# A change to a kernel

A Trainium2 kernel in raw Bass. Each change is traced through the code before it is run; then its result is given, and at the end why.

## The inputs

From the reference program:

~~~python
D_MODEL = 2048
BATCH = 1
SEQ = 256
DEPTH = 1
SB_HEADS = 8
SB_HEAD_DIM = 128
SB_WIDTH = SB_HEADS * SB_HEAD_DIM
MLA_HEADS = 8
MLA_NOPE_DIM = 128
MLA_ROPE_DIM = 64
MLA_V_DIM = 128
MLA_Q_RANK = 512
MLA_KV_RANK = 256
MLA_WIDTH = MLA_HEADS * MLA_V_DIM
MLA_QK_DIM = MLA_NOPE_DIM + MLA_ROPE_DIM
MIX_WIDTH = SB_WIDTH + MLA_WIDTH
ROPE_THETA = 10000.0
Q_BLOCK = 128
IN_PROJ_WIDTH = 3 * SB_WIDTH + MLA_Q_RANK + MLA_KV_RANK + MLA_ROPE_DIM
IN_SPLITS = [SB_WIDTH, 2 * SB_WIDTH, 3 * SB_WIDTH, 3 * SB_WIDTH + MLA_Q_RANK,
             3 * SB_WIDTH + MLA_Q_RANK + MLA_KV_RANK]
PEER_HEADS = 8
PEER_N_KEYS = 128
PEER_N_EXPERTS = PEER_N_KEYS * PEER_N_KEYS
PEER_QUERY_DIM = 256
PEER_HALF = PEER_QUERY_DIM // 2
PEER_TOPK = 16
PEER_CHUNK = 128
NORM_EPS = 1e-6
kernel_name = "hymba_sba_mla_peer_adaln_block"
_drawn_inputs = setup_inputs
def setup_inputs(seed: int = 0) -> dict:
    key = jax.random.key(seed)
    ks = jax.random.split(key, 24)
    f32 = jnp.float32
    D = D_MODEL
    def nrm(k, shape, scale):
        return jax.random.normal(k, shape, f32) * scale
    def gain(k, shape):
        return 1.0 + 0.02 * jax.random.normal(k, shape, f32)
    offset = jax.random.randint(ks[2], (BATCH, 1), 0, 1024, dtype=jnp.int32)
    positions = (offset + jnp.arange(SEQ, dtype=jnp.int32)[None, :]).astype(jnp.int32)
    return {
        "x": nrm(ks[0], (BATCH, SEQ, D), 1.0),
        "c": nrm(ks[1], (BATCH, D), 1.0),
        "positions": positions,
        "w_ada": nrm(ks[3], (DEPTH, D, 6 * D), D ** -0.5),
        "b_ada": nrm(ks[4], (DEPTH, 6 * D), 0.02),
        "norm1_g": gain(ks[5], (DEPTH, D)),
        "w_in": nrm(ks[6], (DEPTH, D, IN_PROJ_WIDTH), D ** -0.5),
        "mla_q_norm_g": gain(ks[7], (DEPTH, MLA_Q_RANK)),
        "w_uq": nrm(ks[8], (DEPTH, MLA_Q_RANK, MLA_HEADS * MLA_QK_DIM), MLA_Q_RANK ** -0.5),
        "mla_kv_norm_g": gain(ks[9], (DEPTH, MLA_KV_RANK)),
        "w_ukv": nrm(ks[10], (DEPTH, MLA_KV_RANK, MLA_HEADS * (MLA_NOPE_DIM + MLA_V_DIM)), MLA_KV_RANK ** -0.5),
        "out_norm_sba_g": gain(ks[11], (DEPTH, SB_WIDTH)),
        "out_norm_mla_g": gain(ks[12], (DEPTH, MLA_WIDTH)),
        "w_o": nrm(ks[13], (DEPTH, MIX_WIDTH, D), MIX_WIDTH ** -0.5),
        "norm2_g": gain(ks[14], (DEPTH, D)),
        "w_peer_q": nrm(ks[15], (DEPTH, D, PEER_HEADS * PEER_QUERY_DIM), D ** -0.5),
        "peer_keys1": nrm(ks[16], (DEPTH, PEER_HEADS, PEER_N_KEYS, PEER_HALF), PEER_HALF ** -0.5),
        "peer_keys2": nrm(ks[17], (DEPTH, PEER_HEADS, PEER_N_KEYS, PEER_HALF), PEER_HALF ** -0.5),
        "peer_u": nrm(ks[18], (DEPTH, PEER_N_EXPERTS, D), D ** -0.5),
        "peer_v": nrm(ks[19], (DEPTH, PEER_N_EXPERTS, D), PEER_HEADS ** -0.5),
        "final_norm_g": gain(ks[20], (D,)),
    }
def setup_inputs(seed=0):
    import zlib
    import numpy as np
    out = dict(_drawn_inputs(seed))
    spreads = {}
    factors = {'norm1_g': 3.943,
     'mla_q_norm_g': 8.0,
     'mla_kv_norm_g': 4.349,
     'out_norm_sba_g': 14.246,
     'out_norm_mla_g': 14.623,
     'norm2_g': 10.403,
     'final_norm_g': 8.47}
    for name, (base, spread) in spreads.items():
        noise = np.random.default_rng([zlib.crc32(name.encode()), seed]).standard_normal(out[name].shape)
        drawn = base * np.exp(spread * noise) if base else spread * noise
        out[name] = __import__('jax').numpy.asarray(drawn.astype(out[name].dtype))
    for name, factor in factors.items():
        out[name] = (out[name] * factor).astype(out[name].dtype)
    return out
~~~

## The kernel

This version passes the check below. Parts that the changes do not touch are left out, as marked.

~~~python
import math
from contextlib import ExitStack
import numpy as np
import concourse.bass as bass
from concourse import mybir
ALU = mybir.AluOpType
ACT = mybir.ActivationFunctionType
AX = mybir.AxisListType
F32 = mybir.dt.float32
F32R = mybir.dt.float32r
I32 = mybir.dt.int32
U32 = mybir.dt.uint32
P = 128
D = 2048
KC = D // P
T = 256
TT = T // P
H = 8
# ... lines 19 to 26 left out
QP = P // 4
KB = 1024
def build(nc, x, c, positions, w_ada, b_ada, norm1_g, w_in, mla_q_norm_g, w_uq, mla_kv_norm_g,
          w_ukv, out_norm_sba_g, out_norm_mla_g, w_o, norm2_g, w_peer_q, peer_keys1, peer_keys2,
          peer_u, peer_v, final_norm_g, out):
    ctx = ExitStack()
    nc_sem = lambda name: ctx.enter_context(nc.semaphore(name))
    BASE = 16512
    A, B, C, E = BASE, BASE + 128 * KB, BASE + 172 * KB, BASE + 196 * KB
# ... lines 36 to 43 left out
    ring = [at(f"ring{s}", A + 32 * KB * s, [P, 32 * KB // 4]) for s in range(3)]
# ... lines 45 to 83 left out
    acc4 = at("acc4", B + 40 * KB, [P, 2, 512])
# ... lines 85 to 135 left out
    ps = nc.alloc_psum_tensor("ps", [P, 8, 512], F32)
    x2_dram = nc.dram_tensor("x2_scratch", (P, TT * D), F32, kind="Internal").ap()
    g2_dram = nc.dram_tensor("g2_scratch", (1, D), F32, kind="Internal").ap()
    filled = [nc_sem(f"bank{b}_filled") for b in range(8)]
    emptied = [nc_sem(f"bank{b}_emptied") for b in range(8)]
# ... lines 141 to 153 left out
    def full(eng, name):
        b, o = unit[name]
        eng.wait_ge(filled[b], o + 1)
# ... lines 157 to 159 left out
    def copied(eng, name):
        b, o = unit[name]
        eng.wait_ge(emptied[b], o + 1)
    class Steps:
        def __init__(self, name):
            self.sem, self.n = nc_sem(name), 0
# ... lines 166 to 169 left out
        def wait(self, eng, n=None):
            eng.wait_ge(self.sem, self.n if n is None else n)
    vec_steps, act_steps, pool_steps = Steps("vector_steps"), Steps("scalar_steps"), Steps("gpsimd_steps")
    ada_view = w_ada[0].rearrange("(kc p) n -> p kc n", p=P)
    ring_loaded = [nc_sem(f"ring{s}_loaded") for s in range(3)]
    ring_loads = [[], [], []]
    ring_read = [[], [], []]
    item = {}
    ada_summed = nc_sem("ada_summed")
    ada_columns = nc_sem("ada_columns")
    def plan_load(name, slot, read_by, pieces=1):
        item[name] = (slot, len(ring_loads[slot]))
        ring_loads[slot].append((ring_loads[slot] or [0])[-1] + pieces)
        ring_read[slot].append(read_by)
    def load(eng, name, *pieces):
        slot, n = item[name]
        if n:
            eng.wait_ge(*ring_read[slot][n - 1])
        for dst, src in pieces:
            eng.dma_start(dst, src).then_inc(ring_loaded[slot], 16)
    def loaded(eng, name):
        slot, n = item[name]
        eng.wait_ge(ring_loaded[slot], 16 * ring_loads[slot][n])
        return ring[slot]
    def unit_read(name):
        return (filled[unit[name][0]], unit[name][1] + 1)
    KH = KC // 2
    HALVED = 8
    ada_part_loaded = [nc_sem(f"ada_part{a}_loaded") for a in range(2)]
    ada_half_summed = nc_sem("ada_half_summed")
    def ada_load(eng, k):
        slot = item[f"ada{k}"][0]
        load(eng, f"ada{k}", (ring[slot][:, :].rearrange("p (kc n) -> p kc n", kc=KC),
                              ada_view[:, :, 512 * k:512 * k + 512]))
    def ada_load_parts(eng, k, first=False, parts=(0, 1)):
        for a in parts:
            if not first:
                eng.wait_ge(*((ada_half_summed, k - HALVED), (ada_summed, k))[a])
            eng.dma_start(ring[2][:, 4096 * a:4096 * a + 4096].rearrange("p (kc n) -> p kc n", kc=KH),
                          ada_view[:, KH * a:KH * a + KH, 512 * k:512 * k + 512]).then_inc(ada_part_loaded[a], 16)
    def ada_sum(k, acc=acc, chunks=range(KC)):
        dve = nc.vector
        a = acc[:, k % 2, :]
        if k < HALVED:
            w = loaded(dve, f"ada{k}")[:, :].rearrange("p (kc n) -> p kc n", kc=KC)
        else:
            w = ring[2][:, :].rearrange("p (kc n) -> p kc n", kc=KC)
        if k >= 2 and 0 in chunks:
            dve.wait_ge(ada_columns, k - 1)
        for kc in chunks:
            if k >= HALVED and kc % KH == 0:
                dve.wait_ge(ada_part_loaded[kc // KH], 16 * (k - HALVED + 1))
            if kc == 0:
                ins = nc.vector.tensor_scalar(a, w[:, 0, :], cact[:, 0:1], None, ALU.mult)
            else:
                ins = nc.vector.scalar_tensor_tensor(out=a, in0=w[:, kc, :], scalar=cact[:, kc:kc + 1],
                                                     in1=a, op0=ALU.mult, op1=ALU.add)
            if k >= HALVED and kc == KH - 1:
                ins.then_inc(ada_half_summed, 1)
                dve.wait_ge(ada_half_summed, k - HALVED + 1)
            elif kc < KC - 1:
                vec_steps.add(ins)
                vec_steps.wait(dve)
        if kc == KC - 1:
            ins.then_inc(ada_summed, 1)
    def ada_cols(k, acc=acc):
        pe = nc.tensor
        pe.wait_ge(ada_summed, k + 1)
        for b in range(4):
            ins = nc.tensor.matmul(ps[:, 7, 4 * k + b:4 * k + b + 1], acc[:, k % 2, P * b:P * b + P],
                                   ones[:, 0:1], start=True, stop=True)
        ins.then_inc(ada_columns, 1)
    ada_bias = nc_sem("ada_bias_added")
    def ada_finish(part, count):
        nc.vector.wait_ge(ada_columns, 4 * (part + count))
# ... lines 245 to 252 left out
    win_view = w_in[0].rearrange("(kc p) n -> p kc n", p=P)
    def load_group(eng, name, view, col, width, kc):
        slot = item[name][0]
        load(eng, name, (ring[slot][:, 0:kc * width].rearrange("p (kc n) -> p kc n", kc=kc),
                         view[:, :, col:col + width]))
    const_ready, vec_loaded, x_loaded, pos_loaded = map(nc_sem, ("const_ready", "vec_loaded", "x_loaded", "pos_loaded"))
    silu_exp, silu_ready, mod1_ready, row_var, row_std, row_rstd = map(
        nc_sem, ("silu_exp", "silu_ready", "mod1_ready", "row_var", "row_std", "row_rstd"))
# ... lines 261 to 280 left out
    for n in range(4):
        plan_load(f"w_o{n}", n % 2, unit_read(f"w{n}_1"))
# ... lines 283 to 288 left out
    with nc.Block() as block:
        @block.sync
        def _(sp):
# ... lines 292 to 298 left out
            load_group(sp, name, win_view, col, width, KC)
# ... lines 300 to 330 left out
        def _(pe):
# ... lines 332 to 335 left out
            for k in range(8):
                ada_cols(k)
# ... lines 338 to 354 left out
        def _(dve):
# ... lines 356 to 366 left out
            for k in range(8):
                ada_sum(k)
                if k == 2:
                    dve.wait_ge(row_var, 1)
                    nc.vector.tensor_scalar(st[:, 2:4], st[:, 0:2], 1.0 / D, EPS, ALU.mult, ALU.add).then_inc(row_var, 1)
                    dve.wait_ge(row_std, 1)
                    nc.vector.reciprocal(st[:, 2:4], st[:, 2:4]).then_inc(row_rstd, 1)
            ada_finish(0, 2)
            dve.wait_ge(ada_bias, 1)
            nc.vector.scalar_tensor_tensor(out=a1c[:, :], in0=modc[:, SC1:SC1 + KC], scalar=1.0,
                                           in1=vcA[:, 0:KC], op0=ALU.add, op1=ALU.mult).then_inc(mod1_ready, 1)
    lat_ms, lat_var, lat_std, lat_rstd, lat_normed, kpad_ready, trig_arg, trig_ready, qpe_ready = map(
        nc_sem, ("lat_ms", "lat_var", "lat_std", "lat_rstd", "lat_normed", "kpad_ready", "trig_arg", "trig_ready", "qpe_ready"))
    wuq_view = w_uq[0].rearrange("(kc p) n -> p kc n", p=P)
    wukv_view = w_ukv[0].rearrange("(kc p) n -> p kc n", p=P)
    wo_view = w_o[0].rearrange("(kc p) n -> p kc n", p=P)
    wpq_view = w_peer_q[0].rearrange("(a b i) n -> a i b n", a=4, i=QP)
    def load_wpq(eng, n):
        w = ring[item[f"w_pq{n}"][0]][:, :].rearrange("p (b n) -> p b n", b=KC)
        load(eng, f"w_pq{n}", *((w[QP * a:QP * a + QP], wpq_view[a, :, :, 512 * n:512 * n + 512]) for a in range(4)))
    def group(eng, name, width, kc):
        return loaded(eng, name)[:, 0:kc * width].rearrange("p (kc n) -> p kc n", kc=kc)
    def contract(pe, name, half, lhs, rhs, kc):
        for k in range(kc):
            ins = nc.tensor.matmul(half, lhs(k), rhs(k), start=(k == 0), stop=(k == kc - 1))
        return ins
    with nc.Block() as block:
        @block.sync
        def _(sp):
            for name, col, width in IN_ITEMS[1:]:
                load_group(sp, name, win_view, col, width, KC)
            load_group(sp, "w_uq", wuq_view, 0, H * 192, QR // P)
# ... lines 399 to 405 stand in the diff
            for u in range(8):
                bank = take(pe, f"hT{u}")
                for k in range(2):
                    for t in range(TT):
                        ins = nc.tensor.transpose(bank[:, T * k + P * t:T * k + P * t + P],
                                                  xs[:, t, P * (2 * u + k):P * (2 * u + k) + P], ident[:, :])
                fill(ins, f"hT{u}")
            for u in range(8):
                copied(pe, f"hT{u}")
            ada_next = [8]
            for name, _, width in IN_ITEMS:
                w = group(pe, name, width, KC)
                for i in range(2):
                    bank = take(pe, f"{name}_{i}")
                    if name[0] in "cv":
                        ins = contract(pe, name, bank[:, 0:width], lambda k: hT[:, k, P * i:P * i + P],
                                       lambda k: w[:, k, :], KC)
                    else:
                        for b in range(2):
                            ins = contract(pe, name, bank[:, T * b:T * b + T],
                                           lambda k: w[:, k, P * (2 * i + b):P * (2 * i + b) + P],
                                           lambda k: hT[:, k, :], KC)
                    fill(ins, f"{name}_{i}")
                if name != "cq":
                    ada_cols(ada_next[0])
                    ada_next[0] += 1
            ada_cols(15)
            pe.wait_ge(lat_normed, TT)
# ... lines 434 to 462 left out
            wr = w.rearrange("p kc (h n) -> p kc h n", h=H)
# ... lines 464 to 476 left out
            wr = w.rearrange("p kc (h n) -> p kc h n", h=H)
# ... lines 478 to 552 left out
        def _(dve):
# ... lines 554 to 588 left out
            ada_sum(8)
            ada_sum(9)
# ... lines 591 to 610 left out
            for k in range(10, 16):
                ada_sum(k)
# ... lines 613 to 617 left out
                r1, r2 = (rt[:, k, :].rearrange("p (h n) -> p h n", h=H) for k in range(2))
                v.add(nc.vector.tensor_tensor(r1, bank[:, :, 0:HALF], cs, ALU.mult))
                step(nc.vector.tensor_tensor(r2, bank[:, :, HALF:ROPE], sn, ALU.mult))
                step(nc.vector.tensor_tensor(q[:, :, 0:HALF], r1, r2, ALU.subtract))
                v.add(nc.vector.tensor_tensor(r1, bank[:, :, HALF:ROPE], cs, ALU.mult))
                ins = nc.vector.tensor_tensor(r2, bank[:, :, 0:HALF], sn, ALU.mult)
                empty(ins, f"qpe{t}")
                copied(dve, f"qpe{t}")
                nc.vector.tensor_tensor(q[:, :, HALF:ROPE], r1, r2, ALU.add).then_inc(qpe_ready, 1)
                dve.wait_ge(qpe_ready, t + 1)
            ada_finish(2, 2)
    JOBS = 2 * H
    neg_abs, log_term, decay_ready, log_weight, weight_exp, weights_ready = map(
        nc_sem, ("neg_abs", "log_term", "decay_ready", "log_weight", "weight_exp", "weights_ready"))
    row_max, row_exp, probs_ready, squares_ready, squares_summed, x2_loaded = map(
        nc_sem, ("row_max", "row_exp", "probs_ready", "squares_ready", "squares_summed", "x2_loaded"))
    SCALED, DECAY, WEIGHT = 0, 1, 2
    PROB, PROBT = 0, 1
    def diagonals(ap):
        return ap.rearrange("p (b n) -> p b n", n=P)[:, 0:3:2, :]
    def steps(k, *stages):
        return [(s, k - lag) for lag, s in stages if 0 <= k - lag < JOBS]
    with nc.Block() as block:
        @block.sync
        def _(sp):
            for n in range(2):
                load_group(sp, f"w_o{n}", wo_view, 512 * n, 512, KC)
            full(sp, "z14")
# ... lines 646 to 652 stand in the diff
                h, bank = j // 2, take(pe, f"z{j}")
                if j % 2 == 0:
                    nc.tensor.matmul(bank[:, 0:T], sbk[:, h, 0:P], sbq[:, h, :], start=True, stop=True)
                    ins = nc.tensor.matmul(bank[:, T:T + P], sbk[:, h, P:T], sbq[:, h, P:T], start=True, stop=True)
                else:
                    for i in range(TT):
                        o = bank[:, P * i:P * i + P * (i + 1)]
                        nc.tensor.matmul(o, qnT[:, h, P * i:P * i + P], knT[:, h, 0:P * (i + 1)], start=True, stop=False)
                        ins = nc.tensor.matmul(o, qpeT[:, h // 2, P * i:P * i + P], kpeT[:, h % 2, 0:P * (i + 1)],
                                               start=False, stop=True)
                fill(ins, f"z{j}")
            def middle(j):
                k, bank = (j // 2) % 2, take(pe, f"r{j}")
                if j % 2 == 0:
                    pe.wait_ge(decay_ready, j // 2 + 1)
                    d = za[k][:, DECAY, :]
                    nc.tensor.matmul(bank[:, 0:T], tri[:, :], d[:, 0:T], start=True, stop=False)
                    nc.tensor.matmul(bank[:, P:T], ones[:, :], d[:, T:T + P], start=False, stop=True)
                    ins = nc.tensor.matmul(bank[:, T:T + P], tri[:, :], d[:, T:T + P], start=True, stop=True)
                else:
                    pe.wait_ge(probs_ready, j // 2 + 1)
                    for b in range(3):
                        ins = nc.tensor.transpose(bank[:, P * b:P * b + P], ma[k][:, PROB, P * b:P * b + P], ident[:, :])
                fill(ins, f"r{j}")
            def values(j):
                h, k = j // 2, (j // 2) % 2
                if j % 2 == 0:
                    pe.wait_ge(weights_ready, h + 1)
                    w, val = za[k][:, WEIGHT, :], sbv
                else:
                    copied(pe, f"r{j}")
                    w, val = ma[k][:, PROBT, :], vm
                bank = take(pe, f"o{j}")
                nc.tensor.matmul(bank[:, 0:T], val[:, 0, P * h:P * h + P], w[:, 0:T], start=True, stop=False)
                fill(nc.tensor.matmul(bank[:, P:T], val[:, 1, P * h:P * h + P], w[:, T:T + P], start=False, stop=True),
                     f"o{j}")
            def squares(j):
                pe.wait_ge(squares_ready, j + 1)
                nc.tensor.matmul(ps[:, 6 - j % 2, 0:T], ones[:, :], sq[:, j % 2, :], start=(j < 2),
                                 stop=(j >= JOBS - 2)).then_inc(squares_summed, 1)
            for b in (5, 6):
                pe.wait_ge(emptied[b], used[b])
# ... lines 695 to 700 stand in the diff
                if j % 2 == 0:
                    b = full(act, f"z{j}")
                    empty(nc.scalar.activation(za[(j // 2) % 2][:, SCALED, :], b[:, 0:384], ACT.Copy, scale=SB_SCALE), f"z{j}")
            def first(j):
                h, k = j // 2, (j // 2) % 2
                if j % 2 == 0:
                    w = za[k][:, WEIGHT, :]
                    act.wait_ge(neg_abs, h + 1)
                    act_steps.add(nc.scalar.activation(w, w, ACT.Exp))
                    act_steps.wait(act)
                    nc.scalar.activation(w, w, ACT.Ln, bias=1.0).then_inc(log_term, 1)
                else:
                    act.wait_ge(row_max, h + 1)
                    for i in range(TT):
                        s = ma[k][:, PROB, P * i:P * i + P * (i + 1)]
                        ins = nc.scalar.activation(s, s, ACT.Exp, bias=mxd[:, k, 2 + i:3 + i], scale=MLA_SCALE,
                                                   accum_out=mxd[:, k, 4 + i:5 + i])
                    ins.then_inc(row_exp, 1)
            def second(j):
                h, k = j // 2, (j // 2) % 2
                if j % 2 == 0:
                    w = za[k][:, WEIGHT, :]
                    act.wait_ge(log_weight, h + 1)
                    nc.scalar.activation(w, w, ACT.Exp).then_inc(weight_exp, 1)
                else:
                    b = full(act, f"r{j}")
                    empty(nc.scalar.copy(ma[k][:, PROBT, :], b[:, 0:384]), f"r{j}")
            def head_out(j):
# ... lines 729 to 736 left out
            for k in range(JOBS + 5):
# ... lines 738 to 740 left out
        def _(dve):
# ... lines 742 to 768 left out
                    d = za[k][:, DECAY, :]
                    dve.wait_ge(log_term, h + 1)
                    step(nc.vector.scalar_tensor_tensor(out=d, in0=za[k][:, SCALED, :], scalar=0.0,
                                                        in1=za[k][:, WEIGHT, :], op0=ALU.max, op1=ALU.add))
                    nc.vector.tensor_tensor(diagonals(d), diagonals(d), mask_sb[:, :].unsqueeze(1).broadcast_to([P, 2, P]),
                                            ALU.mult).then_inc(decay_ready, 1)
            def second(j):
                h, k = j // 2, (j // 2) % 2
                if j % 2 == 0:
                    w = za[k][:, WEIGHT, :]
                    b = full(dve, f"r{j}")
                    empty(nc.vector.scalar_tensor_tensor(out=w, in0=b[:, 0:384], scalar=-1.0, in1=za[k][:, SCALED, :],
                                                         op0=ALU.mult, op1=ALU.add), f"r{j}")
                    copied(dve, f"r{j}")
                    nc.vector.tensor_scalar(w, w, 0.0, None, ALU.min).then_inc(log_weight, 1)
                else:
                    dve.wait_ge(row_exp, h + 1)
                    step(nc.vector.reciprocal(mxd[:, k, 6:8], mxd[:, k, 4:6]))
                    for i in range(TT):
                        s = ma[k][:, PROB, P * i:P * i + P * (i + 1)]
                        ins = nc.vector.tensor_scalar(s, s, mxd[:, k, 6 + i:7 + i], None, ALU.mult)
                    ins.then_inc(probs_ready, 1)
            def masked(j):
                h, k = j // 2, (j // 2) % 2
                if j % 2 == 0:
                    w = za[k][:, WEIGHT, :]
                    dve.wait_ge(weight_exp, h + 1)
                    nc.vector.tensor_tensor(diagonals(w), diagonals(w), mask_sb[:, :].unsqueeze(1).broadcast_to([P, 2, P]),
                                            ALU.mult).then_inc(weights_ready, 1)
# ... lines 798 to 803 stand in the diff
        nc_sem, ("mix_high", "mix_low", "weights_high", "weights_low_by_vector", "weights_low_by_gpsimd", "weights_high_read"))
    x2_stored, h2_high, a2_ready, sh2_ready, keys_loaded = map(
# ... lines 806 to 811 stand in the diff
            self.slot = item[name][0]
            self.high = high[self.c % len(high)]
            self.depth = len(high)
# ... lines 815 to 821 stand in the diff
            nc.scalar.copy(self.high[:, :], self.whole).then_inc(made, 1)
        def low_count(self, by_vec, by_pool):
            return (by_vec, self.c // 4 + 1) if self.k % 4 == 0 else (by_pool, 3 * (self.c // 4) + self.k % 4)
        def make_low(self, eng, ops, high_made, done):
            eng.wait_ge(high_made, self.c + 1)
            ops.tensor_tensor(self.low, self.whole, self.high[:, :].bitcast(F32), ALU.subtract).then_inc(done, 1)
    def quartered(rows, t):
        return rows[:, t, :].rearrange("p (b a i) -> p a b i", a=4, i=QP)
    def in_quarters(rows, t):
        return rows[:, t, :].rearrange("p (a b i) -> p a b i", a=4, i=QP)
    def h2_evict(eng, u):
        bank = full(eng, f"h2T{u}")
        for k in range(2):
            ch = 2 * u + k
            if eng is nc.scalar:
                ins = nc.scalar.activation(h2T[:, ch, :], bank[:, T * k:T * k + T], ACT.Identity,
                                           bias=sh2q[:, ch:ch + 1], scale=a2q[:, ch:ch + 1])
            else:
                ins = nc.vector.tensor_scalar(h2T[:, ch, :], bank[:, T * k:T * k + T], a2q[:, ch:ch + 1],
                                              sh2q[:, ch:ch + 1], ALU.mult, ALU.add)
        empty(ins, f"h2T{u}")
# ... lines 843 to 852 stand in the diff
        @block.gpsimd
        def _(pool):
            for a in range(4):
                for r in range(4):
                    ins = nc.gpsimd.tensor_copy(quarter(sh2q, a, r), modc[QP * r:QP * r + QP, SH2 + 4 * a:SH2 + 4 * a + 4])
            ins.then_inc(sh2_ready, 1)
            pool.wait_ge(sh2_ready, 1)
            for n in range(4):
# ... lines 861 to 870 stand in the diff
                bank = take(pe, f"gb{g}")
                for q in range(4):
                    col = modc[:, G1 + 4 * g + q:G1 + 4 * g + q + 1]
                    ins = nc.tensor.matmul(bank[:, P * q:P * q + P], col.broadcast_to([P, P]), ident[:, :], start=True, stop=True)
                fill(ins, f"gb{g}")
            for n in range(4):
                banks = [take(pe, f"w{n}_{t}") for t in range(TT)]
                for k in range(KC):
                    w = Chunk(f"w_o{n}", n, k, wo_high)
                    if n == 0:
                        pe.wait_ge(mix_low, k + 1)
                    pe.wait_ge(*w.low_count(w_low_vec, w_low_pool))
                    for t in range(TT):
                        tokens = slice(P * t, P * t + P)
                        nc.tensor.matmul(banks[t], mix_high_part[:, k, tokens], w.high[:, :], start=(k == 0), stop=False)
                        ins = nc.tensor.matmul(banks[t], mix_low_part[:, k, tokens], w.high[:, :], start=False, stop=False)
                    ins.then_inc(w_high_read, 1)
                    for t in range(TT):
# ... lines 889 to 897 stand in the diff
                bank = take(pe, f"h2T{u}")
                for k in range(2):
                    for t in range(TT):
                        ins = nc.tensor.transpose(bank[:, T * k + P * t:T * k + P * t + P],
                                                  xs2[:, t, P * (2 * u + k):P * (2 * u + k) + P], ident[:, :])
                fill(ins, f"h2T{u}")
        @block.scalar
        def _(act):
            for g in range(4):
                b = full(act, f"gb{g}")
                empty(nc.scalar.copy(g1b[:, 512 * g:512 * g + 512], b), f"gb{g}")
            act.wait_ge(grp_var, 2)
            nc.scalar.activation(rs_g[:, :, :], rs_g[:, :, :], ACT.Sqrt).then_inc(grp_std, 1)
            def square(m):
                n, t = m // 2, m % 2
                act.wait_ge(x2_part, m + 1)
                if m:
                    act.wait_ge(x2_squared, m)
                nc.scalar.activation(junk2[:, :], x2[:, t, 512 * n:512 * n + 512], ACT.Square,
                                     accum_out=st[:, 8 + 4 * t + n:9 + 4 * t + n]).then_inc(x2_squared, 1)
            for n in range(4):
                for k in range(KC):
                    if n == 0:
                        act.wait_ge(mix_ready, k + 1)
                        nc.scalar.copy(mix_high_part[:, k, :], mix[:, k, :]).then_inc(mix_high, 1)
                    Chunk(f"w_o{n}", n, k, wo_high).make_high(act, w_high, w_high_read)
                    if n and k == 8:
                        square(2 * n - 2)
                        square(2 * n - 1)
# ... lines 927 to 937 left out
        def _(dve):
# ... lines 939 to 946 left out
            def weights_low(n, k):
                Chunk(f"w_o{n}", n, k, wo_high).make_low(dve, nc.vector, w_high, w_low_vec)
            def mixed_low(h):
                dve.wait_ge(mix_high, h + 1)
                nc.vector.tensor_tensor(mix_low_part[:, h, :], mix[:, h, :], mix_high_part[:, h, :].bitcast(F32),
                                        ALU.subtract).then_inc(mix_low, 1)
            for h in range(2 * H):
                nc.vector.scalar_tensor_tensor(out=mix[:, h, :], in0=mix[:, h, :], scalar=vcB[:, 22 + h:23 + h],
                                               in1=rs_g[:, h // H, :], op0=ALU.mult, op1=ALU.mult).then_inc(mix_ready, 1)
                if h >= 2:
                    mixed_low(h - 2)
                    if h % 4 == 2:
                        weights_low(0, h - 2)
            mixed_low(2 * H - 2)
            mixed_low(2 * H - 1)
            dve.wait_ge(x2_loaded, 16)
            copied(dve, "gb3")
            def residual(m):
                n, t = m // 2, m % 2
                cols = slice(512 * n, 512 * n + 512)
                b = full(dve, f"w{n}_{t}")
                if m >= 2:
                    dve.wait_ge(x2_part, m - 1)
                empty(nc.vector.tensor_tensor(tmpo[:, m % 2, :], b, g1b[:, cols], ALU.mult), f"w{n}_{t}")
                copied(dve, f"w{n}_{t}")
                nc.vector.tensor_tensor(x2[:, t, cols], x2[:, t, cols], tmpo[:, m % 2, :], ALU.add).then_inc(x2_part, 1)
            for n in range(4):
                if n:
                    weights_low(n, 0)
# ... lines 976 to 985 stand in the diff
            step(nc.vector.reduce_sum(st[:, 0:2], st[:, 8:16].rearrange("p (t n) -> p t n", n=4), AX.X))
# ... lines 987 to 992 stand in the diff
                for r in range(4):
                    o, i, cols = quarter(a2q, a, r), slice(QP * r, QP * r + QP), slice(4 * a, 4 * a + 4)
                    ins = nc.vector.scalar_tensor_tensor(out=o, in0=modc[i, SC2:SC2 + KC][:, cols], scalar=1.0,
                                                         in1=vcA[i, KC:2 * KC][:, cols], op0=ALU.add, op1=ALU.mult)
            ins.then_inc(a2_ready, 1)
            dve.wait_ge(x2_rstd, 1)
            nc.vector.tensor_scalar(quartered(xs2, 1), in_quarters(x2, 1), st[:, 3:4], None, ALU.mult).then_inc(xs2_vec, 1)
            dve.wait_ge(a2_ready, 1)
            dve.wait_ge(sh2_ready, 1)
            for u in range(0, 8, 2):
                h2_evict(nc.vector, u + 1)
    g2_stored = nc_sem("g2_stored")
    u_loaded = [nc_sem(f"u{s}_loaded") for s in range(3)]
    v_loaded = [nc_sem(f"v{s}_loaded") for s in range(3)]
    u_view = peer_u[0].rearrange("(s q j) (a c) -> j a q s c", j=NTILES, q=QP, a=4)
    UP = 64
    def load_u_tile(eng, slot, tile):
        for a in range(4):
            eng.dma_start(ubuf[slot][QP * a:QP * a + QP, :].rearrange("q (s c) -> q s c", s=4), tile(a)).then_inc(u_loaded[slot], 16)
    v_view = peer_v[0].rearrange("(p j) d -> j p d", j=NTILES)
    with nc.Block() as block:
        @block.sync
        def _(sp):
            for n in range(1, 4):
                load_wpq(sp, n)
            load_u_tile(sp, 0, lambda a: u_view[0, a])
            load_u_tile(sp, 1, lambda a: u_view[1, a])
            sp.wait_ge(ada_columns, 24)
            load_u_tile(sp, 2, lambda a: u_view[2, a])
            copied(sp, "g2r")
            sp.dma_start(g2_dram.rearrange("o (r q) -> (o r) q", q=P), g2row[:, :]).then_inc(g2_stored, 16)
# ... lines 1024 to 1030 stand in the diff
            pe.wait_ge(keys_loaded, 32)
            for u in range(4):
                bank = take(pe, f"kT{u}")
                for q in range(4):
                    ins = nc.tensor.transpose(bank[:, P * q:P * q + P], knat[:, u // 2, 4 * (u % 2) + q, :], ident[:, :])
                fill(ins, f"kT{u}")
            def query(u):
                w = group(pe, f"w_pq{u // 2}", 512, KC)
                bank = take(pe, f"p{u}")
                for s in range(2):
                    b = 2 * (u % 2) + s
                    ins = contract(pe, "", bank[:, T * s:T * s + T], lambda k: w[:, k, P * b:P * b + P],
                                   lambda k: h2T[:, k, :], KC)
                fill(ins, f"p{u}")
            def score(u):
                copied(pe, f"p{u}")
                bank = take(pe, f"sc{u}")
                for s in range(2):
                    for t in range(TT):
                        ins = nc.tensor.matmul(bank[:, P * (2 * s + t):P * (2 * s + t) + P], pq[:, u % 2, s, P * t:P * t + P],
                                               kT[:, H * s + u, :], start=True, stop=True)
                fill(ins, f"sc{u}")
            query(0)
            for u in range(4):
                copied(pe, f"kT{u}")
            for u in range(H):
# ... lines 1057 to 1063 stand in the diff
        @block.scalar
        def _(act):
            for u in range(4):
                b = full(act, f"kT{u}")
                empty(nc.scalar.copy(kT[:, 4 * u:4 * u + 4, :].rearrange("p h n -> p (h n)"), b), f"kT{u}")
            def query(u):
                b = full(act, f"p{u}")
                if u >= 2:
                    full(act, f"sc{u - 2}")
                empty(nc.scalar.copy(pq[:, u % 2, :, :].rearrange("p s t -> p (s t)"), b), f"p{u}")
            query(0)
            for u in range(8):
                nc.scalar.copy(h2s[:, 2 * u:2 * u + 2, 0, :], h2T[:, 2 * u:2 * u + 2, :]).then_inc(h2_high, 1)
            act.wait_ge(x2_stored, 16)
            for u in range(H):
                if u + 1 < H:
                    query(u + 1)
                b = full(act, f"sc{u}")
                empty(nc.scalar.copy(s_all[:, :, 2 * u:2 * u + 2, :], b.rearrange("p (s t n) -> p t s n", s=2, t=TT)), f"sc{u}")
# ... lines 1083 to 1089 stand in the diff
                    vec_steps.add(nc.vector.tensor_tensor(h2s[:, c, 1, :], h2T[:, c, :], h2s[:, c, 0, :].bitcast(F32), ALU.subtract))
            ada_finish(5, 1)
            b = full(dve, "g2r")
            empty(nc.vector.tensor_copy(g2row[:, :], b[0:KC, 0:P]), "g2r")
    transposed, high_ready, multiplied, hid_ready = map(nc_sem, ("u_transposed", "u_high_ready", "u_multiplied", "hid_ready"))
    vec_low_ready, pool_low_ready = nc_sem("u_low_ready_by_vector"), nc_sem("u_low_ready_by_gpsimd")
    best_shifted, best_exp, gate_ready = map(nc_sem, ("best_shifted", "best_exp", "gate_ready"))
    FIRST, TURN, TOPK_TURNS, LAST = 2, 3, 2 * TT * H, 3
    TURNS = (NTILES - FIRST - LAST) // TURN
    assert FIRST + TURN * TURNS + LAST == NTILES
    POOL_LOW = (0, 1, 3)
    VEC_LOW = tuple(g for g in range(4) if g not in POOL_LOW)
    class Tile:
        def __init__(self, base, turn=0):
            self.base, self.turn = base, turn
            self.n = base + TURN * turn
            self.slot = base % 3
        def group(self, g):
            return 4 * self.n + g
        def early(self, n):
            return isinstance(self.n, int) and self.n < n
        def low_ready(self, g):
            sem, mine = (pool_low_ready, POOL_LOW) if g in POOL_LOW else (vec_low_ready, VEC_LOW)
            return sem, len(mine) * self.n + mine.index(g) + 1
    def low(eng, tile, g):
        eng.wait_ge(high_ready, tile.group(g) + 1)
        (nc.gpsimd if g in POOL_LOW else nc.vector).tensor_tensor(
            ulo[g][:, :], uT[g][:, :], uhi[g][:, :].bitcast(F32), ALU.subtract).then_inc(tile.low_ready(g)[0], 1)
    with nc.Block() as block:
# ... lines 1119 to 1197 left out
        def _(dve):
# ... lines 1199 to 1211 left out
            def top16(part, side, src, again):
# ... lines 1213 to 1215 left out
                elif part == 1:
                    nc.vector.max_index(first[1], first[0], src)
                    nc.vector.match_replace(again, first[0], src, -3e38)
                elif part == 2:
# ... lines 1220 to 1254 left out
            def topk(part, i):
                if part == 0:
                    topk_load(i)
                elif part < 9:
                    side = (part - 1) // 4
                    top16((part - 1) % 4, side, wk[:, 0, side, :], wk[:, 1, side, :])
                elif part == 9:
                    topk_candidates()
                elif part < 14:
                    top16(part - 10, 2, cand[:, 0, :], cand[:, 1, :])
                elif part == 15:
                    topk_places(i)
                elif part == 17:
                    topk_match()
                elif part == 19:
                    topk_pick()
                elif part == 21:
                    topk_select(i)
            def body(tile, turn=None, part=0, last=False):
                for g in range(4):
# ... lines 1275 to 1278 left out
                    elif not last:
# ... lines 1280 to 1302 left out
    slots_turned, slots_ready, columns_negated, distance_ready, slot_copied, slot_seen = map(
        nc_sem, ("slots_turned", "slots_ready", "columns_negated", "distance_ready", "slot_copied", "slot_seen"))
    rows_ready, columns_ready, fourth_ready, gates_made, gated = map(
        nc_sem, ("rows_ready", "columns_ready", "fourth_ready", "gates_made", "gated"))
# ... lines 1307 to 1394 left out
    v_high, v_low, h_high, h_low, down = map(nc_sem, ("v_high", "v_low", "hid_high", "hid_low", "down"))
    x2_back, g2_back, fg_loaded, y_scaled, y_added, y_squared, y_var, y_std, y_rstd, y_done, out_stored = map(
        nc_sem, ("x2_back", "g2_back", "fg_loaded", "y_scaled", "y_added", "y_squared", "y_var", "y_std", "y_rstd", "y_done", "out_stored"))
# ... lines 1398 to 1404 left out
    def down_tiles(eng, body):
        for j in range(VFIRST):
            body(Down(j))
        with eng.Fori(0, (NTILES - VFIRST) // VTURN) as i:
            for k in range(VTURN):
                body(Down(VFIRST + k, i))
    with nc.Block() as block:
# ... lines 1412 to 1467 left out
        def _(dve):
# ... lines 1469 to 1484 left out
            for t in range(TT):
                for c in range(4):
                    cols = slice(512 * c, 512 * c + 512)
                    nc.vector.tensor_tensor(yo[:, t, cols], ps[:, 4 * t + c, :], g2b[:, cols], ALU.mult).then_inc(y_scaled, 1)
                    dve.wait_ge(y_scaled, 4 * t + c + 1)
                    nc.vector.tensor_tensor(yo[:, t, cols], yo[:, t, cols], x2r[:, t, cols], ALU.add).then_inc(y_added, 1)
# ... lines 1491 to 1499 left out
_INS = ["x", "c", "positions", "w_ada", "b_ada", "norm1_g", "w_in", "mla_q_norm_g", "w_uq", "mla_kv_norm_g", "w_ukv",
        "out_norm_sba_g", "out_norm_mla_g", "w_o", "norm2_g", "w_peer_q", "peer_keys1", "peer_keys2", "peer_u",
# ... lines 1502 to 1515 left out
~~~

## The check

Each version is built for the chip and then run in the instruction-level simulator with its race detector on. The run must end, and the outputs must be finite and agree with the reference within bounds. A version can fail by a data race, a semaphore race, a deadlock, NaN or inf, wrong values, a read of memory that it has not written, or a refusal by the build. The simulator fills memory that was never written with NaN and refuses most reads of bytes that still belong to an earlier tile.

## Change 1, to the kernel above

~~~diff
--- before.py
+++ after.py
@@ -399,7 +399,7 @@
             load_group(sp, "w_ukv", wukv_view, 0, 2 * n_in, KVR // P)
         @block.gpsimd
         def _(pool):
-            for k in range(8, 16):
+            for k in range(8, 17):
                 ada_load_parts(pool, k, first=(k == 8))
         @block.tensor
         def _(pe):
@@ -646,7 +646,8 @@
             sp.dma_start(x2[:, :, :], x_view).then_inc(x2_loaded, 16)
         @block.gpsimd
         def _(pool):
-            ada_load_parts(pool, 16)
+            for k in range(17, 19):
+                ada_load_parts(pool, k)
         @block.tensor
         def _(pe):
             def scores(j):
@@ -695,6 +696,8 @@
             for k in range(JOBS + 5):
                 for stage, j in steps(k, (0, scores), (2, middle), (4, values), (5, squares)):
                     stage(j)
+                if k in (12, 20):
+                    ada_cols(16 + k // 20)
         @block.scalar
         def _(act):
             def scaled(j):
@@ -798,6 +801,9 @@
             for k in range(JOBS + 5):
                 for stage, j in steps(k, (1, decay), (2, second), (3, masked), (0, begin)):
                     stage(j)
+                if 2 <= k < JOBS + 2:
+                    o = k - 2
+                    ada_sum(16 + o // 8, chunks=range(2 * (o % 8), 2 * (o % 8) + 2))
     grp_var, grp_std, mix_ready, x2_part, x2_squared, x2_var, x2_std, x2_rstd, xs2_act, xs2_vec = map(
         nc_sem, ("grp_var", "grp_std", "mix_ready", "x2_part", "x2_squared", "x2_var", "x2_std", "x2_rstd", "xs2_act", "xs2_vec"))
     mix_high, mix_low, w_high, w_low_vec, w_low_pool, w_high_read = map(
@@ -806,6 +812,14 @@
         nc_sem, ("x2_stored", "h2_high", "a2_ready", "sh2_ready", "keys_loaded"))
     def quarter(t, a, r):
         return t[QP * a:QP * a + QP, :].rearrange("p (q r) -> p r q", r=4)[:, r, :]
+    wo_half_loaded = [nc_sem(f"w_o{n}_first_half_loaded") for n in (2, 3)]
+    def load_halves(eng, n):
+        name = f"w_o{n}"
+        w = ring[item[name][0]][:, :].rearrange("p (kc n) -> p kc n", kc=KC)
+        cols = slice(512 * n, 512 * n + 512)
+        eng.wait_ge(w_high_read, KC * (n - 2) + KH + 1)
+        eng.dma_start(w[:, 0:KH, :], wo_view[:, 0:KH, cols]).then_inc(wo_half_loaded[n - 2], 16)
+        load(eng, name, (w[:, KH:KC, :], wo_view[:, KH:KC, cols]))
     class Chunk:
         def __init__(self, name, n, k, high):
             self.c, self.name, self.k = KC * n + k, name, k
@@ -815,7 +829,9 @@
             self.whole = ring[self.slot][:, 512 * k:512 * k + 512]
             self.low = ring_low[self.slot][:, 512 * k:512 * k + 512]
         def make_high(self, act, made, read):
-            if self.k == 0:
+            if self.c >= 2 * KC and self.k == 0:
+                act.wait_ge(wo_half_loaded[self.c // KC - 2], 16)
+            elif self.k == (KH if self.c >= 2 * KC else 0):
                 loaded(act, self.name)
             if self.c >= self.depth:
                 act.wait_ge(read, self.c - self.depth + 1)
@@ -843,10 +859,10 @@
     with nc.Block() as block:
         @block.sync
         def _(sp):
-            load_group(sp, "w_o2", wo_view, 512 * 2, 512, KC)
+            load_halves(sp, 2)
             for s, k in enumerate((peer_keys1, peer_keys2)):
                 sp.dma_start(knat[:, s, :, :], k[0].rearrange("h n q -> n h q")).then_inc(keys_loaded, 16)
-            load_group(sp, "w_o3", wo_view, 512 * 3, 512, KC)
+            load_halves(sp, 3)
             load_wpq(sp, 0)
             sp.wait_ge(x2_part, 8)
             sp.dma_start(x2_dram, x2[:, :, :].rearrange("p t d -> p (t d)")).then_inc(x2_stored, 16)
@@ -861,10 +877,10 @@
                 for k in range(KC):
                     if k % 4:
                         Chunk(f"w_o{n}", n, k, wo_high).make_low(pool, nc.gpsimd, w_high, w_low_pool)
-                    if k == 11 and n < 3:
-                        ada_load_parts(pool, 17 + n, parts=(0,))
-                    if k == 2 and n > 0:
-                        ada_load_parts(pool, 16 + n, parts=(1,))
+                    if k == 11 and n in (1, 2):
+                        ada_load_parts(pool, 18 + n, parts=(0,))
+                    if k == 2 and n > 1:
+                        ada_load_parts(pool, 17 + n, parts=(1,))
         @block.tensor
         def _(pe):
             for g in range(4):
@@ -889,9 +905,9 @@
                         ins = nc.tensor.matmul(banks[t], mix_high_part[:, k, P * t:P * t + P], w.low, start=False, stop=(k == KC - 1))
                         if k == KC - 1:
                             fill(ins, f"w{n}_{t}")
-                    if k == 5 and n > 0:
-                        ada_cols(15 + n, acc4)
-            ada_cols(19, acc4)
+                    if k == 5 and n > 1:
+                        ada_cols(16 + n, acc4)
+            ada_cols(20, acc4)
             pe.wait_ge(xs2_act, 1)
             pe.wait_ge(xs2_vec, 1)
             for u in range(8):
@@ -976,10 +992,10 @@
                     weights_low(n, 4)
                     residual(2 * n - 2)
                     residual(2 * n - 1)
-                for q in range(4):
-                    ada_sum(16 + n, acc4, range(4 * q, 4 * q + 4))
-                    if n and q < 2:
-                        weights_low(n, 8 + 4 * q)
+                    for q in range(4):
+                        ada_sum(17 + n, acc4, range(4 * q, 4 * q + 4))
+                        if q < 2:
+                            weights_low(n, 8 + 4 * q)
             residual(6)
             residual(7)
             dve.wait_ge(x2_squared, 8)
@@ -987,6 +1003,7 @@
             nc.vector.tensor_scalar(st[:, 2:4], st[:, 0:2], 1.0 / D, EPS, ALU.mult, ALU.add).then_inc(x2_var, 1)
             dve.wait_ge(x2_std, 1)
             nc.vector.reciprocal(st[:, 2:4], st[:, 2:4]).then_inc(x2_rstd, 1)
+            dve.wait_ge(ada_columns, 21)
             ada_finish(4, 1)
             dve.wait_ge(ada_bias, 3)
             for a in range(4):
@@ -1024,7 +1041,7 @@
             sp.wait_ge(x2_stored, 16)
         @block.gpsimd
         def _(pool):
-            for k in range(20, 24):
+            for k in range(21, 24):
                 ada_load_parts(pool, k)
         @block.tensor
         def _(pe):
@@ -1057,7 +1074,7 @@
                 if u + 1 < H:
                     query(u + 1)
                 score(u)
-                if u % 2:
+                if u % 2 and u > 1:
                     ada_cols(20 + u // 2)
             pe.wait_ge(ada_bias, 4)
             fill(nc.tensor.transpose(take(pe, "g2r")[0:KC, 0:P], modc[:, G2:G2 + KC], ident[:, :]), "g2r")
@@ -1083,7 +1100,8 @@
         @block.vector
         def _(dve):
             for k in range(20, 24):
-                ada_sum(k)
+                if k > 20:
+                    ada_sum(k)
                 for u in range(2 * (k - 20), 2 * (k - 20) + 2):
                     dve.wait_ge(h2_high, u + 1)
                     c = slice(2 * u, 2 * u + 2)
~~~

### Trace

1. Hunks in order.
 - Block 2 pool: `range(8, 17)`, so ada load 16 into `ring[2]` moves here. `ada_part_loaded`.
 - Block 3 pool: loads 17 and 18 in place of 16.
 - Block 3 PE: `ada_cols(16)` at k=12 and `ada_cols(17)` at k=20. PSUM bank 7, default `acc`.
 - Block 3 vector: `ada_sum(16 + o // 8, ...)` two chunks per trip, k=2..17. `acc`, `cact`, `ring[2]`, `vec_steps`.
 - New `wo_half_loaded` (2 semaphores) and `load_halves`: ring slots 0 and 1, `w_high_read`.
 - `make_high`: new waits at k=0 and k=8 for c>=32.
 - Block 4 sync: `load_halves` for w_o2 and w_o3.
 - Block 4 pool: parts of 19 and 20.
 - Block 4 PE: `ada_cols` 18, 19, 20 on `acc4`.
 - Block 4 vector: sums 18..20 under `if n:`; a new wait `ada_columns, 21`.
 - Block 5: loads 21..23, columns 21..23, sums 21..23.

2. Is each ada index loaded, summed and turned into columns exactly once? Loads: 8..16, 17..18, then part 0 of `18 + n` at n=1,2 (19, 20) and part 1 of `17 + n` at n=2,3 (19, 20), then 21..23. Sums: 8..15, then 16 for o=0..7 and 17 for o=8..15, `17 + n` for n=1..3 (18, 19, 20), then 21..23. Columns: up to 15, 16 + 12//20 = 16, 16 + 20//20 = 17, `16 + n` for n=2,3 (18, 19), 20, then 20 + u//2 for u=3,5,7 (21, 22, 23). All sequences are complete and ascending, so the counted waits keep their meaning.

3. Does a load of `ring[2]` overwrite bytes still being summed? Load 16 waits `ada_half_summed` >= 8 (sums 8..15 past their halves) and `ada_summed` >= 16. Load 17 part 0 waits half 9, incremented by sum 16's kc=7 instruction at o=3; part 1 waits `ada_summed` >= 17, at o=7. Load 18 waits 10 and 18. The chain within a sum waits after each chunk before the last, so the increment implies the earlier reads ended. At most one load per part semaphore is in flight, since the next waits on a sum that waited for the full count. The GPSIMD-issued DMA adds 16 only when all data has landed. This area holds.

4. Does splitting `ada_sum` over trips break its waits? `chunks` is range(0,2), (2,4), ... (14,16). kc=0 comes only in the first, taking `dve.wait_ge(ada_columns, k - 1)`: 15 for k=16, 16 for k=17, both met by `ada_cols(15)` in block 2. `kc % KH == 0` hits at kc=0 and 8, both first in their ranges: part waits 16*9 for k=16, 16*10 for k=17. kc=7 ends range(6,8) and takes the half branch with its own wait. kc=15 ends the last range and increments `ada_summed`. In between, `vec_steps.wait(dve)` closes each read-after-write on `a`, also before the next trip. Nothing else touches the local name `o`.

5. Can block 3 deadlock? The vector engine finishes sum 16 at k=9, sum 17 at k=17. PE waits for `ada_summed` 17 after its trip 12 and 18 after its trip 20. The vector trips before those need scores, middles, values and activations that PE and ScalarE issued by then: decay j=k-1, second j=k-2, masked j=k-3, begin j=k, with PE's `middle` at lag 2 and `values` at lag 4. PE trip k precedes its ada wait. The vector engine's extra waits are for DMAs that only need earlier sums. No cycle.

6. Is bank 7 safe in block 3? `ps[:, 7, 4 * k + b ...]` writes columns 64..71 with start=True, which clears the bank's bits on all quadrants. `squares` keeps its long accumulations in `6 - j % 2`, banks 6 and 5, which are not touched. The bank plan of z, r and o units is left out. PE order at least puts both columns between complete stages, so no open group of those units would be cut; whether a unit's reader sits on bank 7 is not shown. The earlier reader, `ada_finish(2, 2)`, stands ahead of sum 16 on the vector engine, and `ada_cols(16)` waits for `ada_summed` 17.

7. Are the bytes of default `acc` free in block 3? Its address line and those of za, ma and mix are left out; `acc4` at B+40 KB is the block 4 substitute, and the old block 5 sums used `acc` again. `cact` was read in blocks 4 and 5 before, so it lives through block 3. The printed lines show no conflict for `acc`.

8. Does the early half load overwrite w_o0 while in use? For n=2 the wait is `w_high_read` >= 16*0+8+1 = 9; the DMA writes chunks 0..7 of slot 0. The ninth increment sits on chunk 8's `mix_low_part` matmul. Before it PE waited `low_count` for chunks 0..8, so every subtraction of 0..7 has read `whole`, and that subtraction waited on `high_made`, so the ScalarE copies ended as well. If `ring_low` shares bytes with `ring`, PE's `w.low` matmuls come after the increment of their own chunk: chunk 7's are issued before chunk 8's. The Trainium skill states that matmuls start and complete in program order, so the extra +1 covers them. For n=3: 16+9 = 25, which is c=24 of w_o1, chunks 0..7 of slot 1. The last boundary is met exactly.

9. Second half and readers: `load` waits `ring_read`, the fill of w0_1 (or w1_1), whose last matmul is k=15. `make_high` at c=32, k=0 waits `wo_half_loaded[0]` 16; at k=8 `loaded(act, ...)`; c=48 uses index 1. For c<32 the `elif` compares with 0 as before. Subtractions wait `high_made`, so they inherit the loads. One DMA per new semaphore, hence 16 is right.

10. Block 4 cycles? Pool at n=1, k=11 waits half 11, from sum 18's kc=7, which follows `weights_low(1, 8)`. That needs the high of c=24; the pool has already made lows up to k=11, so PE and ScalarE can reach it. Pool at n=2, k=2 waits `ada_summed` 19, the end of vector trip n=1: after `weights_low(1, 12)`, whose high c=28 can need PE reads only of earlier chunks; pool lows 13..15 of n=1 precede its wait. PE at n=2, k=5 waits `ada_summed` 19, already due from trip 1; at n=3, k=5 waits 20 from trip 2. Sum 20 reuses `acc4[:, 0]` and waits `ada_columns` 19, from `ada_cols(18)` at n=2, k=5. Sum 19 waits 18, from block 3. Residuals need w{n-1}, filled by then. Sync's wait for 25 stands behind loads that are due. No loop of waits.

11. `ada_cols(20, acc4)` now writes bank 7 near `ada_finish(4, 1)`, which by itself waits only 4*5 = 20. Could PE write while the vector engine reads? The skill makes that a `PSUM_COLLISION`. The new `dve.wait_ge(ada_columns, 21)` stands just before; the next writer is `ada_cols(21)`, which waits sum 21, behind `ada_finish` on the vector queue. Closed by that line. The wait is reachable since sum 20 ended in trip n=3.

12. Block 5: load 21 waits half 13 and `ada_summed` 21, both from block 4. Sum 21 waits columns 20, sum 22 waits 21, sum 23 waits 22. `sp.wait_ge(ada_columns, 24)` and `ada_finish(5, 1)` reach 4*6 = 24. The h2 low loop still runs four trips.

13. Weighing. Every printed count closes. The riskiest new access is the half DMA over slot 0 and 1, closed by `eng.wait_ge(w_high_read, KC * (n - 2) + KH + 1)` with PE's order; next is bank 7 beside `ada_finish(4, 1)`, closed by the wait for 21. What remains open is only the hidden placement of `acc` and the bank plan in block 3. The forecast is a pass.

Verdict before the run: it passes the check (chance of passing: 80 in 100).

### Result

The version passed the check.

## Why change 1 passed

A near version failed with a data race:

~~~text
PsumBankConflict: PSUM bank conflict (core 0): DVE READ(ps) and the earlier PE WRITE(ps) both use PSUM bank 7, partitions 0-31, and nothing orders them: the earlier instruction is PE instruction #1134 and engine DVE is only synchronized with PE instructions through #1130.
Prior Instruction I-3163 :  PE Matmult out=[dt.float32@ps_set+3667:[[4096, 128], [1, 1]]] in=[dt.float32@ones_140_set:[[128, 128], [1, 1]], dt.float32@acc4_101_set+384:[[1024, 128], [1, 128]]] start_tensor_calc=True stop_tensor_calc=True tile_size=(128, 128) tile_position=(0, 0)  update:S[ada_columns]++1
[cut]
~~~

From that version to this one:

~~~diff
--- before.py
+++ after.py
@@ -1004,4 +1004,5 @@
             dve.wait_ge(x2_std, 1)
             nc.vector.reciprocal(st[:, 2:4], st[:, 2:4]).then_inc(x2_rstd, 1)
+            dve.wait_ge(ada_columns, 21)
             ada_finish(4, 1)
             dve.wait_ge(ada_bias, 3)
~~~

The tightest place is bank 7 at the end of the fourth block. `ada_finish(4, 1)` itself waits for `ada_columns` 4 * 5 = 20. The change moves `ada_cols(20, acc4)` just ahead of it on PE, and that call raises the count from 20 to 21. Count 20 is already met by `ada_cols(19, acc4)`, so only the added `dve.wait_ge(ada_columns, 21)` orders the read after the four new matmuls.

The near version lacks exactly that line. In its message the PE write starts at 3667 = 7 * 512 + 83, and 83 = 4 * 20 + 3. So it is the last matmul of `ada_cols(20, acc4)`; `acc4` offset 384 = 128 * 3 agrees. DVE is synchronized through #1130, four instructions short of #1134. The DVE instruction is not named; it is likely the bank read in `ada_finish(4, 1)`.

The columns differ, but the rule, from the PSUM page and the message alike, goes by bank and partitions: two engines must be ordered on one bank and quadrant.

In the original kernel `ada_cols(19, acc4)` was the last there, so 20 was exact. `ada_cols(20)` came in the next block, behind `ada_sum(20)`, which follows `ada_finish(4, 1)` on the vector queue.

On a chip. No chip run of this version is shown, and a pass in the simulator leaves that open.

The trace in hindsight. The forecast was right. Step 11 decided it: `ada_finish(4, 1)` "by itself waits only 4*5 = 20" against a writer that makes 21, closed by the new wait. The near run confirms that hazard, though step 13 ranked it second to the half DMA. Steps 6 and 7 rested on the left-out bank plan and the address of `acc`; the pass settles those doubts for the simulator. The half DMA's exact count, 9 and 25 in step 8, recounts correctly; a smaller count there was not run.

To carry over. When a PSUM write moves ahead of another engine's read of the same bank, recount the reader's semaphore threshold against the moved write's own increment, even if the columns differ.
